# A change to a kernel

A Trainium2 kernel in raw Bass. Each change is traced through the code before it is run; then its result is given, and at the end why.

## The inputs

From the reference program:

~~~python
D_MODEL = 1024
BATCH = 1
SEQ = 256
DEPTH = 1
CHUNK = 64
HEAD_DIM = 64
N_Q_HEADS = 16
N_KV_HEADS = 2
Q_PER_KV = N_Q_HEADS // N_KV_HEADS
WINDOW = 128
WINDOW_CHUNKS = WINDOW // CHUNK
KEYS_PER_BLOCK = WINDOW_CHUNKS * CHUNK
ATTN_WIDTH = N_Q_HEADS * HEAD_DIM
KV_WIDTH = N_KV_HEADS * HEAD_DIM
LRU_WIDTH = D_MODEL
LRU_BLOCKS = 16
LRU_BLOCK_DIM = LRU_WIDTH // LRU_BLOCKS
CONV_WIDTH = 4
LRU_C = 8.0
N_EXPERTS = 32
TOP_K = 4
D_FF = D_MODEL
SWIGLU_ALPHA = 1.702
SWIGLU_LIMIT = 7.0
EXPERT_BLOCK = 256
RMS_EPS = 1e-6
N_MOD = 6
SPLITS = (ATTN_WIDTH, KV_WIDTH, KV_WIDTH, LRU_WIDTH, LRU_WIDTH, D_MODEL, D_MODEL)
PROJ_WIDTH = sum(SPLITS)
SPLIT_POINTS = tuple(int(v) for v in np.cumsum(SPLITS)[:-1])
kernel_name = "hybrid_swa_rglru_moe_block"
~~~

The reference program's inputs, by name, type and shape:

~~~text
x: float32 [1, 256, 1024]
c: float32 [1, 1024]
w_ada: float32 [1, 1024, 6144]
b_ada: float32 [1, 6144]
g_pre_mix: float32 [1, 1024]
g_post_mix: float32 [1, 1024]
w_in: float32 [1, 1024, 5376]
b_in: float32 [1, 5376]
w_conv: float32 [1, 4, 1024]
b_conv: float32 [1, 1024]
w_rg_a: float32 [1, 16, 64, 64]
b_rg_a: float32 [1, 16, 64]
w_rg_x: float32 [1, 16, 64, 64]
b_rg_x: float32 [1, 16, 64]
lru_lambda: float32 [1, 1024]
attn_sinks: float32 [1, 16]
w_br_attn: float32 [1, 1024, 1024]
w_br_lru: float32 [1, 1024, 1024]
w_mix_out: float32 [1, 1024, 1024]
g_pre_moe: float32 [1, 1024]
g_post_moe: float32 [1, 1024]
w_router: float32 [1, 1024, 32]
b_router: float32 [1, 32]
w_up: float32 [1, 32, 1024, 2048]
b_up: float32 [1, 32, 2048]
w_down: float32 [1, 32, 1024, 1024]
b_down: float32 [1, 32, 1024]
~~~

## The kernel

This version passes the check below. Parts that the changes do not touch are left out, as marked.

~~~python
from contextlib import ExitStack
import concourse.bass as bass
from concourse import mybir
F32 = mybir.dt.float32
BF16 = mybir.dt.bfloat16
I32 = mybir.dt.int32
ALU = mybir.AluOpType
ACT = mybir.ActivationFunctionType
AX = mybir.AxisListType.X
P = 128
D = 1024
KT = D // P
S = 256
TH = S // P
HEADS, HD, CHUNK = 16, 64, 64
KEYS = 3 * CHUNK
E = 32
TOPK = 4
CAP = 64
ITEMS = 48
EPS = 1e-6
ALPHA, LIMIT = 1.702, 7.0
MASKED = 1e30
BIG = 8192.0
NEG_SLOPE8 = [-8.0 * 2.0 ** (-8.0 * (h + 1) / HEADS) for h in range(HEADS)]
T_K, T_V, T_X, T_G, T_GA, T_GL, T_END = 8, 9, 10, 18, 26, 34, 42
C_BIN, C_BCONV, C_WCONV, C_BA, C_BX, C_LAM, C_END = 0, 42, 50, 82, 90, 98, 106
L_ADA0, L_IN, L_ATTN, L_LRU, L_MIX, L_END = 0, 4, 23, 25, 27, 29
IN_GROUPS = 11
RIDE = 3
BAYS = 4
SLOTS = 16
GROUPS = SLOTS // 4
T_S, T_PT, T_PV, T_RI = 18, 20, 21, 20
SPREAD = 5
LRU_SMALL = -0.85
def hybrid_block(nc, x, c, w_ada, b_ada, g_pre_mix, g_post_mix, w_in, b_in, w_conv, b_conv, w_rg_a, b_rg_a,
                 w_rg_x, b_rg_x, lru_lambda, attn_sinks, w_br_attn, w_br_lru, w_mix_out, g_pre_moe, g_post_moe,
                 w_router, b_router, w_up, b_up, w_down, b_down, out):
    with ExitStack() as ctx:
        def sb(name, shape, dt=F32):
            return ctx.enter_context(nc.sbuf_tensor(name, shape, dt))
        def sem(name):
            return ctx.enter_context(nc.semaphore(name))
# ... lines 45 to 61 left out
        hT = page_x[:, :, 3:3 + S]
        y_acc, u2 = halves(page_q), halves(page_g)
        u2T = tiles(page_u)
        scale2_b, shift2_b = page_a[:, 0:D], page_a[:, D:2 * D]
# ... lines 66 to 68 left out
        before = sb("before", [P, P])
# ... lines 70 to 87 left out
        bv_b = sb("bv_b", [P, P])
        sinks_b = sb("sinks_b", [P, HEADS])
        sink8 = sb("sink8", [P, HEADS])
        dist_i = page_a[:, 0:TH * KEYS].bitcast(I32).rearrange("p (h k) -> p h k", h=TH)
        dist = sb("dist", [P, TH, KEYS])
        sc = sb("sc", [P, 2, TH, KEYS])
        soft = sb("soft", [P, 2, 8, TH])
        pT = sb("pT", [P, 2, 3, P])
        neg8sp = sb("neg8sp", [P, KT])
        sp_t = sb("sp_t", [P, 6, KT])
        def carve(flat):
            at = [0]
            def take(*shape, rows=P, dt=F32):
                n = 1
                for w in shape:
                    n *= w
                part = flat[0:rows, at[0]:at[0] + n]
                at[0] += n
                assert at[0] <= flat.shape[1]
                if dt != F32:
                    part = part.bitcast(dt)
                return part.rearrange("p (a b) -> p a b", a=shape[0]) if len(shape) == 2 else part
            return take
        of_x = carve(page_x[:, :, :].rearrange("p k t -> p (k t)"))
        of_kz = carve(kz[:, :, :].rearrange("p k t -> p (k t)"))
        of_ga = carve(page_ga[:, :])
        of_sc = carve(sc[:, :, :, :].rearrange("p a b c -> p (a b c)"))
        w_router_sb = of_x(KT, E)
        b_down_sb = of_x(D, rows=E)
        lg, gt, eq, eq_n, mask, gate, posm = (of_x(TH, E) for _ in range(7))
        top8 = of_x(TH, 8)
        allow = of_x(TH, 4)
        b_router_b = sb("b_router_b", [P, E])
        gateT = of_kz(S, rows=E)
        posT = of_kz(S, rows=E)
        iota_i = of_kz(TH, P, dt=I32)
        iota_s = of_kz(TH, P)
        iota_n = of_kz(ITEMS, rows=E)
        item_t = of_kz(2, ITEMS, rows=E)
        key_row = of_ga(E, rows=E)
        key_col = of_ga(2, rows=E)
        place_of = of_ga(E, rows=E)
        wraps = of_ga(E, rows=E)
        expert_id = of_ga(2, rows=E)
        keys = of_ga(E, rows=E)
        rank_t = of_ga(E, rows=E)
        rank_hot = of_ga(E, rows=E)
        at_place = of_ga(E + 2, rows=E)
        ahead_of = of_ga(E + 2, rows=E)
        ahead_t = of_ga(E, rows=E)
        place = of_ga(4, rows=E)
        blocks_b = of_ga(E, rows=E)
        blocks = sb("blocks", [E, 8])
        item_sel = sb("item_sel", [3 * E, ITEMS])
        item_off = of_kz(ITEMS, rows=E)
        pos_item = sb("pos_item", [P, TH, ITEMS])
        gate_item = sb("gate_item", [P, TH, ITEMS])
        T_ID = E + 2
        tab = cols[0:1, 0:T_ID + E].bitcast(I32)
        oh = of_sc(TH, CAP)
        ohg = of_sc(TH, P)
        ohg_h = of_sc(TH, P)
        bsel = of_sc(CAP // 2, rows=3 * E, dt=BF16)
        xgT_flat = bd_a[:, 0:4, :].rearrange("p a b -> p (a b)")
        xgT = xgT_flat.rearrange("p (b j s) -> p b j s", b=4, j=2)
        actT = bd_a[:, 4:8, :].rearrange("p a b -> p (a b)")
        glu = bd_x[:, 0:4, :].rearrange("p a b -> p (a b)")
        lin = bd_x[:, 4:8, :].rearrange("p a b -> p (a b)")
        sig = mod_add[:, 0, :]
        act_sb = mod_add[:, 1, :]
        rows = mod_add[:, 2, :]
        ohgT = mod_mul[:, 0, 0:S]
        b_up_parts = mod_mul[0:3 * E, 1:3, :].rearrange("p a b -> p (a b)").bitcast(BF16)
        act_kept = page_x[:, :, :].rearrange("p k t -> p (k t)")[:, 0:2048].rearrange("p (b n) -> p b n", b=4)
        xg_tok = page_n[:, 0:512]
        scrap = halves(page_q)
        bank = [ctx.enter_context(nc.psum_tensor(f"bank{i}", [P, 512], F32)) for i in range(8)]
        proj = [bank[j][:, 0:256] for j in range(2)]
        small_in = sem("small_in")
        late_in = sem("late_in")
        x_in = sem("x_in")
        c_in = sem("c_in")
        bay_in = [sem(f"bay_in{b}") for b in range(BAYS)]
        load_used = sem("load_used")
        consts = sem("consts")
        g_chain = sem("g_chain")
        v_chain = sem("v_chain")
        a_chain = sem("a_chain")
        route_in = sem("route_in")
        numbers = sem("numbers")
        c_ready = sem("c_ready")
        csig_ready = sem("csig_ready")
        xn_ready = sem("xn_ready")
        sq_ready = sem("sq_ready")
        eps_ready = sem("eps_ready")
        root_ready = sem("root_ready")
        xT_done = sem("xT_done")
        cols_ps = sem("cols_ps")
        cols_ready = sem("cols_ready")
        mod_vec = sem("mod_vec")
        ab_ps = sem("ab_ps")
        ab_ready = sem("ab_ready")
        uT_ready = sem("uT_ready")
        uT_ready_v = sem("uT_ready_v")
        proj_done = sem("proj_done")
        proj_evac = sem("proj_evac")
# ... lines 194 to 210 left out
        lru_w = sem("lru_w")
        lru_root = sem("lru_root")
        hg_ready = sem("hg_ready")
        br_done = sem("br_done")
        br_evac = sem("br_evac")
        merged = sem("merged")
        mix_done = sem("mix_done")
        sum_ready = sem("sum_ready")
        spread_done = sem("spread_done")
        spread_copied = sem("spread_copied")
        sq1_ready = sem("sq1_ready")
        sq2_ready = sem("sq2_ready")
        x1_ready = sem("x1_ready")
        sq3_ready = sem("sq3_ready")
        yacc_done = sem("yacc_done")
        u2_ready = sem("u2_ready")
        u2T_done = sem("u2T_done")
        u2T_ready = sem("u2T_ready")
        lg_done = sem("lg_done")
        top_ready = sem("top_ready")
        gexp_ready = sem("gexp_ready")
        mask_ready = sem("mask_ready")
        pos_done = sem("pos_done")
        posm_ready = sem("posm_ready")
        posT_done = sem("posT_done")
        posT_ready = sem("posT_ready")
        blocks_ready = sem("blocks_ready")
        cum_done = sem("cum_done")
        sel_ready = sem("sel_ready")
        item_done = sem("item_done")
        tab_ready = sem("tab_ready")
        b_up_in = sem("b_up_in")
        b_up_ready = sem("b_up_ready")
        yinit_done = sem("yinit_done")
        yinit_ready = sem("yinit_ready")
        w_slot = [sem(f"w_slot{k}") for k in range(12)]
        slot_used = [sem(f"slot_used{k}") for k in range(12)]
        oh_ready = sem("oh_ready")
        ohg_half = sem("ohg_half")
        ohg_ready = sem("ohg_ready")
        bsel_ready = sem("bsel_ready")
        act_stored = sem("act_stored")
        gather_done = sem("gather_done")
        xg_copied = sem("xg_copied")
        xgT_done = sem("xgT_done")
        xg_ready = sem("xg_ready")
        ohgT_done = sem("ohgT_done")
        ohgT_ready = sem("ohgT_ready")
        glu_ready = sem("glu_ready")
        lin_ready = sem("lin_ready")
        gl_ready = sem("gl_ready")
        sig_ready = sem("sig_ready")
        act_ready = sem("act_ready")
        actT_done = sem("actT_done")
        actT_ready = sem("actT_ready")
        rows_ready = sem("rows_ready")
        comb_done = sem("comb_done")
        y_added = sem("y_added")
        out_done = sem("out_done")
        x_v = x.rearrange("b (h p) d -> (b p) h d", p=P)
        out_v = out.rearrange("b (h p) d -> (b p) h d", p=P)
        ada_v = w_ada.rearrange("l (p k) (m n) -> (l m) p k n", k=KT, m=3)
        in_v = w_in.rearrange("l (k p) n -> (l p) k n", p=P)
        square_v = {n: w.rearrange("l (k p) (c n) -> (l c) p k n", p=P, c=2)
                    for n, w in (("attn", w_br_attn), ("lru", w_br_lru), ("mix", w_mix_out))}
        up_v = w_up.rearrange("l e (k p) f -> (l e) p k f", p=P)
        down_v = w_down.rearrange("l e (q a p) f -> (l e) p q a f", p=P, a=2)
        row = lambda v: v.rearrange("l (k p) -> (l k) p", p=P)
        def loads():
            res = []
            def ada(m, b):
                res.append((bay[len(res) % BAYS].rearrange("p (k n) -> p k n", k=2), ada_v[m, :, 2 * b:2 * b + 2, :]))
# ... lines 283 to 294 left out
        def in_load(g):
            return L_IN + g + max(0, g - RIDE)
        def items_at(engine, p):
            return (engine.value_load(tab[0:1, bass.ds(p, 1)], min_val=0, max_val=ITEMS - 2),
                    engine.value_load(tab[0:1, bass.ds(p + 1, 1)], min_val=1, max_val=ITEMS - 1))
        def group(p, r):
            return ((3 * p + r) & (GROUPS - 1)) * 4
# ... lines 302 to 339 left out
            def load_step(p, turn, last=False):
                ahead = sp.value_load(tab[0:1, bass.ds(p, 1)], min_val=1, max_val=ITEMS)
                load_third(1, p, turn, ahead)
                load_third(2, p, turn, ahead)
                if not last:
                    load_third(0, p + 1, (turn + 1) % GROUPS, ahead)
# ... lines 346 to 353 left out
        def _(g):
            done = [0]
            def link(ins):
                done[0] += 1
                ins.then_inc(g_chain, 1)
                g.wait_ge(g_chain, done[0])
# ... lines 360 to 372 left out
            for bd, w in ((bd_a, w_rg_a), (bd_x, w_rg_x)):
                link(g.memset(bd[:, :, :], 0.0))
                pair = w.rearrange("l (k two) i j -> two (l i) k j", two=2)
                for f in range(2):
                    g.dma_start(bd[64 * f:64 * f + 64, :, 64 * f:64 * f + 64], pair[f]).then_inc(late_in, 16)
            g.memset(kz[:, :, :], 0.0).then_inc(consts, 1)
            g.memset(page_x[:, :, 0:3], 0.0).then_inc(consts, 1)
            link(g.memset(before[:, :], 1.0))
            g.affine_select(out=before[:, :], in_=before[:, :], compare_op=ALU.is_gt, fill=0.0, base=0,
                            pattern=[[1, P]], channel_multiplier=-1).then_inc(consts, 1)
            link(g.iota(dist_i[:, :, :], pattern=[[0, TH], [-1, KEYS]], base=CHUNK, channel_multiplier=1))
            g.tensor_copy(dist[:, :, :], dist_i[:, :, :]).then_inc(consts, 1)
            g.memset(item_sel[:, :], 0.0).then_inc(consts, 1)
            g.wait_ge(attn_ready, HEADS // 2)
            link(g.iota(iota_i[:, :, :], pattern=[[0, TH], [0, 2], [1, CAP]], base=0, channel_multiplier=0))
            link(g.tensor_copy(iota_s[:, :, :], iota_i[:, :, :]))
            link(g.iota(iota_i[0:E, 0, 0:ITEMS], pattern=[[1, ITEMS]], base=0, channel_multiplier=0))
            link(g.tensor_copy(iota_n[:, :], iota_i[0:E, 0, 0:ITEMS]))
            g.wait_ge(merged, KT)
            for dst, n, pattern, base, per in ((key_row, E, [[-1, E]], E - 1, 0), (key_col[:, 0:1], 1, [[0, 1]], E - 1, -1),
                                               (place_of, E, [[SPREAD, E]], SPREAD, 0),
                                               (expert_id, 2, [[0, 2]], 0, 1)):
                link(g.iota(iota_i[0:E, 1, 0:n], pattern=pattern, base=base, channel_multiplier=per))
                link(g.tensor_copy(dst, iota_i[0:E, 1, 0:n]))
            link(g.memset(key_row[:, 0:1], -1e5))
            link(g.memset(key_col[:, 1:2], 1.0))
            link(g.memset(key_col[0:1, 1:2], 0.0))
            link(g.iota(iota_i[0:E, 1, 0:E], pattern=[[SPREAD, E]], base=SPREAD, channel_multiplier=0))
            link(g.tensor_copy(rank_t, iota_i[0:E, 1, 0:E]))
            for j in range(1, SPREAD * E // (E - 1) + 1):
                link(g.tensor_scalar(wraps, rank_t, float(j * (E - 1)), -float(E - 1), ALU.is_ge, ALU.mult))
                link(g.tensor_tensor(place_of, place_of, wraps, ALU.add))
            g.tensor_scalar(place_of, place_of, 1.0, None, ALU.add).then_inc(numbers, 1)
            def pick_bias(i):
                return g.tensor_copy(bsel, item_sel[:, bass.ds(i, 1)].to_broadcast([3 * E, CAP]))
            g.wait_ge(tab_ready, 1)
            n_items = g.value_load(tab[0:1, E:E + 1], min_val=E, max_val=ITEMS - 1)
            pick_bias(0).then_inc(bsel_ready, 1)
            with g.Fori(0, n_items) as i:
                g.wait_ge(slot_used[7], i + 1)
                pick_bias(i + 1).then_inc(bsel_ready, 1)
        @block.scalar
        def _(a):
            for r0, src in ((C_BIN, row(b_in)), (C_BCONV, row(b_conv)),
                            (C_WCONV, w_conv.rearrange("l j (k p) -> (l j k) p", p=P)),
                            (C_BA, b_rg_a.rearrange("l (k a) j -> (l k) (a j)", a=2)),
                            (C_BX, b_rg_x.rearrange("l (k a) j -> (l k) (a j)", a=2)), (C_LAM, row(lru_lambda))):
                a.dma_start(vec_rows[r0:r0 + src.shape[0], :], src).then_inc(small_in, 16)
            a.dma_start(bv_b[:, :], b_in[:, T_V * P:T_V * P + P].to_broadcast([P, P])).then_inc(small_in, 16)
            a.dma_start(sinks_b[:, :], attn_sinks.to_broadcast([P, HEADS])).then_inc(small_in, 16)
            a.dma_start(b_router_b[:, :], b_router.to_broadcast([P, E])).then_inc(small_in, 16)
            def root(src, dst, w=1):
                a.activation(stat[:, dst:dst + w], stat[:, src:src + w], ACT.Sqrt, scale=1.0 / D, bias=eps[:, :])\
                 .then_inc(root_ready, 1)
            a.wait_ge(eps_ready, 1)
            a.wait_ge(c_in, 16)
            a.activation(c_sig[:, :], c_col[:, :], ACT.Sigmoid).then_inc(csig_ready, 1)
            a.wait_ge(x_in, 16)
            for h in range(TH):
                a.activation(page_g[:, D * h:D * h + D], x_tok[:, h, :], ACT.Square,
                             accum_out=stat[:, h:h + 1]).then_inc(sq_ready, 1)
            a.wait_ge(sq_ready, TH)
            root(0, 2, TH)
            a.wait_ge(cols_ready, 1)
            a.wait_ge(lam_in, 1)
            a.activation(sp_t[:, 0, :], sp_t[:, 1, :], ACT.Exp).then_inc(lam_exp, 1)
            a.wait_ge(xT_done, 1)
# ... lines 440 to 465 left out
            def evac_attn(tiles_d):
                for d in tiles_d:
                    a.wait_ge(br_done, d + 1)
                    a.activation(qT[:, d, :], proj[d % 2], ACT.Copy).then_inc(br_evac, 1)
            def lru_exp(half):
                ks = slice(4 * half, 4 * half + 4)
                a.wait_ge(log_a, half + 1)
                a.activation(zT[:, ks, :], rT[:, ks, :], ACT.Exp).then_inc(a_tab, 1)
            def lru_sqrt(half):
                ks = slice(4 * half, 4 * half + 4)
                a.wait_ge(lru_w, half + 1)
                a.activation(zT[:, ks, :], zT[:, ks, :], ACT.Sqrt, scale=-1.0).then_inc(lru_root, 1)
# ... lines 478 to 515 left out
            a.wait_ge(hg_ready, 1)
            a.dma_start(w_router_sb, w_router.rearrange("l (k p) e -> (l p) k e", p=P)).then_inc(route_in, 16)
            a.dma_start(b_down_sb, b_down.rearrange("l e d -> (l e) d")).then_inc(route_in, 16)
            for n, dst in enumerate((gate1_b, shift2_b, scale2_b, gate2_b)):
                a.wait_ge(spread_done, n // 2 + 1)
                for cc in range(2):
                    a.activation(dst[:, 512 * cc:512 * cc + 512], bank[2 + 2 * (n % 2) + cc][:, :], ACT.Copy)\
                     .then_inc(spread_copied, 1)
            for h in range(TH):
                c0 = 4 + 6 * h
# ... lines 526 to 537 left out
                a.activation(u2T[:, 0:4, P * h:P * h + P], bank[4 + 2 * h][:, :].rearrange("p (k t) -> p k t", t=P),
                             ACT.Copy).then_inc(u2T_ready, 1)
            a.wait_ge(top_ready, 1)
            for h in range(TH):
# ... lines 542 to 545 left out
            def sigmoid(i):
                a.wait_ge(glu_ready, i + 1)
                a.activation(sig, glu, ACT.Sigmoid, scale=ALPHA).then_inc(sig_ready, 1)
            def copy_gathered(i):
                a.wait_ge(gather_done, i + 1)
                a.activation(xg_tok, bank[2][:, :], ACT.Copy).then_inc(xg_copied, 1)
            def copy_rows(i):
                a.wait_ge(slot_used[11], i + 1)
                a.activation(rows, bank[4][:, :], ACT.Copy).then_inc(rows_ready, 1)
            with a.Fori(0, E) as p:
                first, end = items_at(a, p)
# ... lines 557 to 575 left out
            for h in range(TH):
                a.wait_ge(yacc_done, h + 1)
                a.activation(u2[:, h, :], y_acc[:, h, :], ACT.Square,
                             accum_out=stat[:, 16 + 2 * h:17 + 2 * h]).then_inc(sq3_ready, 1)
                a.wait_ge(sq3_ready, h + 1)
# ... lines 581 to 586 left out
        def _(pe):
            def landed(n):
                pe.wait_ge(bay_in[n % BAYS], 16 * (n // BAYS + 1))
# ... lines 590 to 598 left out
            def modulation(b, n, ps):
                landed(n)
                w = bay[n % BAYS].rearrange("p (k n) -> p k n", k=2)
                for k in (0, 1):
                    for j in range(4):
                        ins = pe.matmul(ps[32 * j:32 * j + 32, :], c_rep[:, 2 * b + k, :],
                                        w[:, k, 512 * j:512 * j + 512], start=(b == 0 and k == 0),
                                        stop=(b == 3 and k == 1), tile_position=(0, 32 * j))
                ins.then_inc(load_used, 1)
# ... lines 608 to 610 left out
            pe.wait_ge(cols_ready, 1)
            pe.wait_ge(mod_vec, 1)
            for b in range(4):
                ins = pe.transpose(bank[2][:, P * b:P * b + P], mod_add[:, 0, P * b:P * b + P], ident[:, :])
# ... lines 615 to 640 left out
            def scores(h):
                kv, f = h // 8, h % 2
                if h == 0:
                    pe.wait_ge(v_evac, 3)
                    pe.wait_ge(kz_ready, 3)
                    pe.wait_ge(proj_evac, T_K + 1)
                else:
                    pe.wait_ge(negm_ready, h)
                for m in range(TH):
                    ins = pe.matmul(bank[2][:, KEYS * m:KEYS * m + KEYS], qT[:, h // 2, P * m:P * m + P],
                                    kz[:, 2 * kv + f, P * m:P * m + KEYS], start=True, stop=True)
                ins.then_inc(s_done, 1)
            def turn_probs(h):
                pe.wait_ge(p_ready, h + 1)
                if h >= 1:
                    pe.wait_ge(pt_ready, 2 * h)
                for m in range(TH):
                    pe.transpose(bank[3][:, P * m:P * m + P], sc[:, h % 2, m, CHUNK:KEYS], ident[:, :])
                pe.transpose(bank[3][0:CHUNK, 2 * P:3 * P], sc[:, h % 2, 1, 0:CHUNK], ident[:, :])\
                  .then_inc(pt_done, 1)
            def values(h):
                kv, f = h // 8, h % 2
                pe.wait_ge(pt_ready, 2 * h + 2)
                if h >= 2:
                    pe.wait_ge(attn_ready, h // 2)
                o, v = bank[4][64 * f:64 * f + 64, :], slice(64 * kv, 64 * kv + 64)
                pe.matmul(o[:, 0:P], v_tok[:, 0, v], pT[:, h % 2, 0, :], start=True, stop=True)
                pe.matmul(o[:, P:2 * P], v_tok[:, 1, v], pT[:, h % 2, 1, :], start=True, stop=False)
                pe.matmul(o[:, P:2 * P], v_prev[:, v], pT[0:CHUNK, h % 2, 2, :], start=False, stop=True)\
                  .then_inc(pv_done, 1)
            def lru_gates(k):
                pe.wait_ge(xc_ready, k + 1)
                if k == 0:
                    pe.wait_ge(late_in, 16 * 9)
                if k >= 2:
                    pe.wait_ge(ri_ready, 2 * (k - 1))
                ps = bank[5 + k % 2]
                pe.matmul(ps[:, 0:256], bd_a[:, k, :], xcT[:, k, :], start=True, stop=True)
                pe.matmul(ps[:, 256:512], bd_x[:, k, :], xcT[:, k, :], start=True, stop=True).then_inc(ri_done, 1)
            for t in range(T_END):
                column_tile(t)
# ... lines 682 to 717 left out
            def spread(m):
                pe.wait_ge(mod_vec, m + 1)
                for j in range(4):
                    ins = pe.matmul(bank[2 + j][:, :], ones[32 * j:32 * j + 1, :], mod_add[32 * j:32 * j + 1, m, :],
                                    start=True, stop=True, tile_position=(32 * j, 0))
                ins.then_inc(spread_done, 1)
            pe.wait_ge(hg_ready, 1)
            spread(1)
            branch(L_LRU, geluT, KT)
            pe.wait_ge(spread_copied, 4)
            spread(2)
            pe.wait_ge(merged, KT)
            for cc in range(2):
                landed(L_MIX + cc)
            for h in range(TH):
                if h == 1:
                    pe.wait_ge(spread_copied, 8)
                for cc in range(2):
                    w = bay[(L_MIX + cc) % BAYS].rearrange("p (k n) -> p k n", k=KT)
# ... lines 737 to 742 left out
            pe.nop().then_inc(load_used, 1)
            pe.wait_ge(route_in, 32)
            for h in range(TH):
                pe.wait_ge(u2_ready, h + 1)
                for k in range(KT):
                    ins = pe.transpose(bank[4 + 2 * h + k // 4][:, P * (k % 4):P * (k % 4) + P],
                                       u2[:, h, P * k:P * k + P], ident[:, :])
                ins.then_inc(u2T_done, 1)
                pe.wait_ge(u2T_ready, 2 * h + 2)
                for k in range(KT):
                    ins = pe.matmul(bank[0][:, E * h:E * h + E], u2T[:, k, P * h:P * h + P], w_router_sb[:, k, :],
                                    start=(k == 0), stop=(k == KT - 1))
            ins.then_inc(lg_done, 1)
            pe.wait_ge(mask_ready, 1)
            pe.wait_ge(consts, 8)
            pe.matmul(bank[1][:, 0:E], before[:, :], mask[:, 0, :], start=True, stop=True)
            pe.matmul(bank[1][:, E:2 * E], before[:, :], mask[:, 1, :], start=True, stop=False)
            pe.matmul(bank[1][:, E:2 * E], ones[:, :], mask[:, 0, :], start=False, stop=True)
            pe.matmul(bank[2][0:E, 0:2], mask[:, 0, :], ones[:, 0:2], start=True, stop=False)
            pe.matmul(bank[2][0:E, 0:2], mask[:, 1, :], ones[:, 0:2], start=False, stop=True)
            pe.matmul(bank[2][0:E, E:2 * E], ones[:, 0:E], mask[:, 0, :], start=True, stop=False)
            pe.matmul(bank[2][0:E, E:2 * E], ones[:, 0:E], mask[:, 1, :], start=False, stop=True).then_inc(pos_done, 1)
            pe.wait_ge(posm_ready, 2)
            for h in range(TH):
                pe.transpose(bank[3][0:E, P * h:P * h + P], posm[:, h, :], ident[:, :])
            for h in range(TH):
                ins = pe.transpose(bank[3][0:E, S + P * h:S + P * h + P], gate[:, h, :], ident[:, :])
            ins.then_inc(posT_done, 1)
            pe.wait_ge(blocks_ready, 2)
            pe.matmul(bank[2][0:E, 2 * E:3 * E + 2], blocks_b, ahead_of, start=True, stop=True)
            pe.matmul(bank[2][0:1, 4 * E:5 * E], expert_id[:, 0:1], at_place[:, 0:E], start=True, stop=True)\
              .then_inc(cum_done, 1)
            pe.wait_ge(posT_ready, 2)
            pe.wait_ge(u2T_ready, 2 * TH)
            for h in range(TH):
                for cc in range(2):
                    ins = pe.matmul(bank[4 + 2 * h + cc][:, :], gateT[:, P * h:P * h + P],
                                    b_down_sb[:, 512 * cc:512 * cc + 512], start=True, stop=True)
            ins.then_inc(yinit_done, 1)
            pe.wait_ge(sel_ready, 1)
            for h in range(TH):
                pe.matmul(bank[1][:, 64 + ITEMS * h:64 + ITEMS * h + ITEMS], posT[:, P * h:P * h + P],
                          item_sel[0:E, :], start=True, stop=False)
                pe.matmul(bank[1][:, 64 + ITEMS * h:64 + ITEMS * h + ITEMS], ones[0:E, :], item_off[:, :],
                          start=False, stop=True)
            for h in range(TH):
                ins = pe.matmul(bank[1][:, 160 + ITEMS * h:160 + ITEMS * h + ITEMS], gateT[:, P * h:P * h + P],
                                item_sel[0:E, :], start=True, stop=True)
            ins.then_inc(item_done, 1)
            def gather():
                for h in range(TH):
                    for j in range(2):
                        ins = pe.matmul(bank[2][64 * j:64 * j + 64, :], oh[:, h, :], u2[:, h, 512 * j:512 * j + 512],
                                        start=(h == 0), stop=(h == TH - 1))
                ins.then_inc(gather_done, 1)
            def turn_gathered():
                for b in range(4):
                    ins = pe.transpose(bank[2][:, P * b:P * b + P], xg_tok[:, P * b:P * b + P], ident[:, :])
                ins.then_inc(xgT_done, 1)
            def combine(h, cc, to):
                half = slice(64 * cc, 64 * cc + 64)
                return pe.matmul(bank[to][:, :], ohgT[half, P * h:P * h + P], rows[half, :], start=True, stop=True)
            def bias(i):
                pe.wait_ge(bsel_ready, i + 1)
                for cc in range(4):
                    f = cc // 2
                    pe.matmul(bank[cc % 2][64 * f:64 * f + 64, :], bsel[:, :], b_up_parts[:, 512 * cc:512 * cc + 512],
                              start=True, stop=False, skip_group_check=True)
            def up(k, p, at):
                pe.wait_ge(w_slot[k], 16 * p + 16)
                for cc in (0, 2, 1, 3):
                    f = cc // 2
                    ins = pe.matmul(bank[cc % 2][64 * f:64 * f + 64, :], xgT[:, k % 4, k // 4, :],
                                    ring[:, at, 512 * cc:512 * cc + 512], start=False, stop=(k == KT - 1),
                                    skip_group_check=True)
                ins.then_inc(slot_used[k], 1)
            def turn_act(i):
                pe.wait_ge(act_ready, i + 1)
                for j in range(4):
                    ins = pe.transpose(bank[3][:, P * j:P * j + P], act_sb[:, P * j:P * j + P], ident[:, :])
                ins.then_inc(actT_done, 1)
            def down(j, p, at):
                q = 8 + j // 2
                if j % 2 == 0:
                    pe.wait_ge(w_slot[q], 16 * p + 16)
                off = P * (j % 4) + CAP * (j // 4)
                for cc in range(2):
                    ins = pe.matmul(bank[4][64 * cc:64 * cc + 64, :], actT[:, off:off + CAP],
                                    ring[:, at, D * (j % 2) + 512 * cc:D * (j % 2) + 512 * cc + 512],
                                    start=(j == 0), stop=(j == KT - 1))
                if j % 2:
                    ins.then_inc(slot_used[q], 1)
            def turn_hot(i):
                pe.wait_ge(ohg_ready, i + 1)
                for h in range(TH):
                    ins = pe.transpose(bank[5][:, P * h:P * h + P], ohg[:, h, :], ident[:, :])
                ins.then_inc(ohgT_done, 1)
            def expert(p, turn):
# ... lines 841 to 850 left out
                turn_gathered()
                pe.wait_ge(rows_ready, first + 1)
                pe.wait_ge(ohgT_ready, first + 1)
                pe.wait_ge(y_added, 2 * first + 1)
                combine(0, 0, 6)
                combine(0, 1, 7).then_inc(comb_done, 1)
# ... lines 857 to 859 left out
                with pe.If(first + 1 < end):
                    with pe.Fori(first + 1, end) as i:
                        pe.wait_ge(y_added, 2 * first + 3)
                        bias(i)
                        pe.wait_ge(xg_ready, i + 1)
# ... lines 865 to 868 left out
                        pe.wait_ge(xg_copied, i + 2)
                        turn_gathered()
                        turn_act(i)
                pe.wait_ge(actT_ready, first + 1)
                for j in range(KT):
                    down(j, p, down_at + j // 2)
                    if j == 5:
                        pe.wait_ge(y_added, 2 * first + 3)
                        turn_hot(first)
                with pe.If(first + 1 < end):
                    with pe.Fori(first + 1, end) as i:
                        pe.wait_ge(rows_ready, i + 1)
                        pe.wait_ge(ohgT_ready, i + 1)
                        pe.wait_ge(y_added, 2 * i + 1)
                        for cc in range(2):
                            ins = combine(0, cc, 6 + cc)
                        ins.then_inc(comb_done, 1)
                        pe.wait_ge(actT_ready, i + 1)
                        for j in range(KT):
                            down(j, p, down_at + j // 2)
                            if j == 1:
                                pe.wait_ge(y_added, 2 * i + 2)
                                for cc in range(2):
                                    ins = combine(1, cc, 6 + cc)
                                ins.then_inc(comb_done, 1)
                            if j == 3:
                                turn_hot(i)
            pe.wait_ge(tab_ready, 1)
            n_items = pe.value_load(tab[0:1, E:E + 1], min_val=E, max_val=ITEMS - 1)
            pe.wait_ge(oh_ready, 1)
            gather()
            pe.wait_ge(xg_copied, 1)
            turn_gathered()
            pe.wait_ge(yinit_ready, 4)
            pe.wait_ge(b_up_ready, 1)
            with pe.Fori(0, E // GROUPS) as turns:
                for turn in range(GROUPS):
                    expert(GROUPS * turns + turn, turn)
            pe.wait_ge(rows_ready, n_items + 1)
            pe.wait_ge(ohgT_ready, n_items + 1)
            pe.wait_ge(y_added, 2 * n_items + 1)
            for h in range(TH):
                for cc in range(2):
                    ins = combine(h, cc, 6 - 2 * h + cc)
                ins.then_inc(comb_done, 1)
        @block.vector
        def _(v):
            done = [0]
            def link(ins):
                done[0] += 1
                ins.then_inc(v_chain, 1)
                v.wait_ge(v_chain, done[0])
            stt = v.scalar_tensor_tensor
            def rstd(n, at, w=1):
                v.wait_ge(root_ready, n)
                link(v.reciprocal(stat[:, at:at + w], stat[:, at:at + w]))
            v.memset(eps[:, :], EPS).then_inc(eps_ready, 1)
            v.wait_ge(csig_ready, 1)
            link(v.tensor_tensor(c_act[:, :], c_col[:, :], c_sig[:, :], ALU.mult))
            v.tensor_copy(c_rep[:, :, :], c_act[:, :].rearrange("p (k o) -> p k o", o=1).to_broadcast([P, KT, 32]))\
             .then_inc(c_ready, 1)
            rstd(1, 2, TH)
            for h in range(TH):
                v.tensor_scalar(xn[:, h, :], x_tok[:, h, :], stat[:, 2 + h:3 + h], None, ALU.mult).then_inc(xn_ready, 1)
            v.wait_ge(cols_ps, 1)
            v.tensor_copy(cols[:, :], bank[2][:, 0:C_END]).then_inc(cols_ready, 1)
            v.wait_ge(cols_ready, 1)
# ... lines 936 to 959 left out
            def mod_group(m, ps):
                link(stt(out=mod_add[:, m, :], in0=ps, scalar=mod_one[:, m:m + 1], in1=mod_add[:, m, :],
                         op0=ALU.add, op1=ALU.add))
                v.tensor_tensor(mod_add[:, m, :], mod_add[:, m, :], mod_mul[:, m, :], ALU.mult).then_inc(mod_vec, 1)
            v.wait_ge(late_in, 16 * 9)
            v.wait_ge(load_used, 4)
# ... lines 966 to 994 left out
            def soften(h):
                b = h % 2
                v.wait_ge(s_done, h + 1)
                if h >= 2:
                    v.wait_ge(pt_done, h - 1)
                link(stt(out=sc[:, b, :, :].rearrange("p m k -> p (m k)"),
                         in0=dist[:, :, :].rearrange("p m k -> p (m k)"), scalar=NEG_SLOPE8[h],
                         in1=bank[2][:, 0:TH * KEYS], op0=ALU.mult, op1=ALU.add))
                link(v.tensor_reduce(soft[:, b, 0, :], sc[:, b, :, :], AX, ALU.max))
                link(v.tensor_scalar(soft[:, b, 1, :], soft[:, b, 0, :], sink8[:, h:h + 1], -0.125, ALU.max, ALU.mult))
                v.tensor_scalar(soft[:, b, 6, :], soft[:, b, 1, :], sinks_b[:, h:h + 1], None, ALU.add)\
                 .then_inc(negm_ready, 1)
            def normalise(h):
                b = h % 2
                v.wait_ge(exp_done, 3 * h + 3)
                link(v.tensor_tensor(soft[:, b, 4, :], soft[:, b, 2, :], soft[:, b, 3, :], ALU.add))
                link(v.reciprocal(soft[:, b, 5, :], soft[:, b, 4, :]))
                for m in range(TH):
                    ins = v.tensor_scalar(sc[:, b, m, :], sc[:, b, m, :], soft[:, b, 5, m:m + 1], None, ALU.mult)
                    if m == 0:
                        link(ins)
                    else:
                        ins.then_inc(p_ready, 1)
# ... lines 1018 to 1064 left out
            for q in range(KT, 2 * KT):
# ... lines 1066 to 1069 left out
                v.tensor_tensor(glT[:, d, :], glT[:, d, :], gaT[:, d, :], ALU.add).then_inc(merged, 1)
            v.wait_ge(mod_vec, 3)
            v.wait_ge(b_up_in, 16)
            for j in range(3):
# ... lines 1074 to 1077 left out
                else:
                    v.tensor_copy(part, b_up_raw).then_inc(b_up_ready, 1)
            v.wait_ge(spread_copied, 8)
            for h in range(TH):
                c0 = 4 + 6 * h
# ... lines 1083 to 1092 left out
                link(stt(out=u2[:, h, :], in0=x_tok[:, h, :], scalar=stat[:, c0 + 5:c0 + 6], in1=scale2_b,
                         op0=ALU.mult, op1=ALU.mult))
                v.tensor_tensor(u2[:, h, :], u2[:, h, :], shift2_b, ALU.add).then_inc(u2_ready, 1)
                v.wait_ge(u2T_done, h + 1)
                v.tensor_copy(u2T[:, 4:8, P * h:P * h + P], bank[5 + 2 * h][:, :].rearrange("p (k t) -> p k t", t=P))\
                 .then_inc(u2T_ready, 1)
            both = lambda col: col.to_broadcast([P, TH, E])
            v.wait_ge(lg_done, 1)
# ... lines 1101 to 1111 left out
            link(stt(out=eq, in0=eq_n, scalar=float(TOPK), in1=eq, op0=ALU.is_le, op1=ALU.mult))
            v.tensor_tensor(mask, gt, eq, ALU.add).then_inc(mask_ready, 1)
            v.wait_ge(mask_ready, 1)
            v.wait_ge(gexp_ready, TH)
            link(v.tensor_tensor(gate[:, :, :], gate[:, :, :], mask[:, :, :], ALU.mult))
            link(v.tensor_reduce(allow[:, :, 0], gate[:, :, :], AX, ALU.add))
            link(v.reciprocal(allow[:, :, 1], allow[:, :, 0]))
            v.tensor_tensor(gate, gate, both(allow[:, :, 1:2]), ALU.mult).then_inc(posm_ready, 1)
            v.wait_ge(pos_done, 1)
            flat = lambda t: t[:, :, :].rearrange("p h e -> p (h e)")
            link(stt(out=flat(posm), in0=bank[1][:, 0:2 * E], scalar=BIG, in1=flat(mask), op0=ALU.add, op1=ALU.mult))
            v.tensor_scalar(flat(posm), flat(posm), -BIG, None, ALU.add).then_inc(posm_ready, 1)
            link(v.tensor_copy(blocks[:, 4:6], bank[2][0:E, 0:2]))
            link(v.tensor_scalar(blocks[:, 0:2], blocks[:, 4:6], float(CAP), 1.0, ALU.is_gt, ALU.add))
            link(stt(out=blocks[:, 0:2], in0=blocks[:, 4:6], scalar=2.0 * CAP, in1=blocks[:, 0:2],
                     op0=ALU.is_gt, op1=ALU.add))
            stt(out=blocks[:, 0:2], in0=blocks[:, 4:6], scalar=3.0 * CAP, in1=blocks[:, 0:2],
                op0=ALU.is_gt, op1=ALU.add).then_inc(blocks_ready, 1)
            v.wait_ge(numbers, 1)
            link(stt(out=place[:, 0:1], in0=blocks[:, 4:5], scalar=float(E), in1=key_col[:, 0:1],
                     op0=ALU.mult, op1=ALU.add))
            link(stt(out=keys, in0=bank[2][0:E, E:2 * E], scalar=float(E), in1=key_row, op0=ALU.mult, op1=ALU.add))
            link(v.tensor_scalar(rank_t, keys, place[:, 0:1], None, ALU.is_gt))
            link(v.tensor_reduce(place[:, 1:2], rank_t, AX, ALU.add))
            link(v.tensor_scalar(rank_hot, iota_n[:, 0:E], place[:, 1:2], None, ALU.is_equal))
            link(stt(out=rank_t, in0=rank_hot, scalar=key_col[:, 1:2], in1=place_of, op0=ALU.mult, op1=ALU.mult))
            link(v.tensor_reduce(place[:, 2:3], rank_t, AX, ALU.add))
            link(v.tensor_scalar(at_place, iota_n[:, 0:E + 2], place[:, 2:3], None, ALU.is_equal))
            link(v.tensor_scalar(ahead_of, iota_n[:, 0:E + 2], place[:, 2:3], None, ALU.is_gt))
            v.wait_ge(blocks_ready, 1)
            v.tensor_copy(blocks_b, blocks[:, 0:1].to_broadcast([E, E])).then_inc(blocks_ready, 1)
            v.wait_ge(posT_done, 1)
            v.tensor_copy(posT[:, :], bank[3][0:E, 0:S]).then_inc(posT_ready, 1)
            v.tensor_copy(gateT[:, :], bank[3][0:E, S:2 * S]).then_inc(posT_ready, 1)
            v.wait_ge(cum_done, 1)
            link(v.tensor_tensor(ahead_t, at_place[:, 0:E], bank[2][0:E, 2 * E:3 * E], ALU.mult))
            link(v.tensor_reduce(blocks[:, 2:3], ahead_t, AX, ALU.add))
            link(v.tensor_tensor(blocks[:, 6:7], blocks[:, 2:3], blocks[:, 0:1], ALU.add))
            link(v.tensor_scalar(item_t[:, 0, :], iota_n[:, :], blocks[:, 2:3], None, ALU.is_ge))
            link(v.tensor_scalar(item_t[:, 1, :], iota_n[:, :], blocks[:, 6:7], None, ALU.is_lt))
            for j in range(3):
                link(v.tensor_tensor(item_sel[E * j:E * j + E, :], item_t[:, 0, :], item_t[:, 1, :], ALU.mult))
            link(v.tensor_scalar(item_t[:, 0, :], iota_n[:, :], blocks[:, 2:3], -float(CAP), ALU.subtract, ALU.mult))
            stt(out=item_off[:, :], in0=item_t[:, 0, :], scalar=BIG, in1=item_sel[0:E, :],
                op0=ALU.add, op1=ALU.mult).then_inc(sel_ready, 1)
            v.wait_ge(item_done, 1)
            link(v.tensor_scalar(pos_item[:, :, :].rearrange("p h i -> p (h i)"), bank[1][:, 64:64 + TH * ITEMS],
                                 -BIG, None, ALU.add))
            link(v.tensor_copy(gate_item[:, :, :].rearrange("p h i -> p (h i)"), bank[1][:, 160:160 + TH * ITEMS]))
            link(v.tensor_copy(tab[:, 0:E + 2], bank[2][0:1, 2 * E:3 * E + 2]))
            v.tensor_copy(tab[:, T_ID:T_ID + E], bank[2][0:1, 4 * E:5 * E]).then_inc(tab_ready, 1)
            v.wait_ge(tab_ready, 1)
            n_items = v.value_load(tab[0:1, E:E + 1], min_val=E, max_val=ITEMS - 1)
            def add_half(h, n, banks=(6, 7)):
                v.wait_ge(comb_done, n)
                for cc in range(2):
                    part = y_acc[:, h, 512 * cc:512 * cc + 512]
                    ins = v.tensor_tensor(part, part, bank[banks[cc]][:, :], ALU.add)
                return ins
            def same_slot(dst, width, i):
                return v.tensor_tensor(dst, iota_s[:, :, 0:width],
                                       pos_item[:, :, bass.ds(i, 1)].to_broadcast([P, TH, width]), ALU.is_equal)
            same_slot(oh, CAP, 0).then_inc(oh_ready, 1)
            v.wait_ge(yinit_done, 1)
            for h in range(TH):
                for cc in range(2):
                    v.tensor_copy(y_acc[:, h, 512 * cc:512 * cc + 512], bank[4 + 2 * h + cc][:, :])\
                     .then_inc(yinit_ready, 1)
            v.memset(rows, 0.0).then_inc(rows_ready, 1)
            v.memset(ohgT, 0.0).then_inc(ohgT_ready, 1)
            v.wait_ge(yinit_ready, 4)
            v.memset(lin[:, 0:1], 0.0).then_inc(y_added, 1)
            v.wait_ge(xgT_done, 1)
            v.tensor_copy(xgT_flat, bank[2][:, :]).then_inc(xg_ready, 1)
            two = lambda b, o: b[:, o:512:2]
            def activate(i):
                same_slot(oh, CAP, i + 1).then_inc(oh_ready, 1)
                v.wait_ge(slot_used[7], i + 1)
                for b in range(2):
                    ins = v.tensor_scalar(glu[:, 256 * b:256 * b + 256], two(bank[b], 0), LIMIT, None, ALU.min)
                ins.then_inc(glu_ready, 1)
                for b in range(2):
                    ins = v.tensor_scalar(lin[:, 256 * b:256 * b + 256], two(bank[b], 1), LIMIT, -LIMIT,
                                          ALU.min, ALU.max)
                ins.then_inc(lin_ready, 1)
                v.wait_ge(glu_ready, i + 1)
                v.wait_ge(lin_ready, i + 1)
                stt(out=lin, in0=lin, scalar=1.0, in1=glu, op0=ALU.add, op1=ALU.mult).then_inc(gl_ready, 1)
                v.wait_ge(gl_ready, i + 1)
                v.wait_ge(sig_ready, i + 1)
                v.tensor_tensor(act_sb, lin, sig, ALU.mult).then_inc(act_ready, 1)
                v.wait_ge(xgT_done, i + 2)
                v.tensor_copy(xgT_flat, bank[2][:, :]).then_inc(xg_ready, 1)
            def gated_hot(i):
                same_slot(ohg_h, P, i).then_inc(ohg_half, 1)
                v.wait_ge(ohg_half, i + 1)
                v.tensor_tensor(ohg, ohg_h, gate_item[:, :, bass.ds(i, 1)].to_broadcast([P, TH, P]), ALU.mult)\
                 .then_inc(ohg_ready, 1)
            def copy_hot(i):
                v.wait_ge(ohgT_done, i + 1)
                v.tensor_copy(ohgT, bank[5][:, 0:S]).then_inc(ohgT_ready, 1)
            with v.Fori(0, E) as p:
                first, end = items_at(v, p)
                activate(first)
                add_half(0, 2 * first + 1).then_inc(y_added, 1)
                add_half(1, 2 * first + 2, (5, 0)).then_inc(y_added, 1)
                with v.If(first + 1 < end):
                    with v.Fori(first + 1, end) as i:
# ... lines 1220 to 1222 left out
                with v.If(first + 1 < end):
                    with v.Fori(first + 1, end) as i:
                        gated_hot(i)
                        for h in range(TH):
                            add_half(h, 2 * i + h + 1).then_inc(y_added, 1)
                        copy_hot(i)
            for h in range(TH):
                add_half(h, 2 * n_items + h + 1, (6 - 2 * h, 7 - 2 * h)).then_inc(yacc_done, 1)
            for h in range(TH):
                rstd(6 + h, 17 + 2 * h)
                link(stt(out=y_acc[:, h, :], in0=y_acc[:, h, :], scalar=stat[:, 17 + 2 * h:18 + 2 * h], in1=gate2_b,
                         op0=ALU.mult, op1=ALU.mult))
                v.tensor_tensor(x_tok[:, h, :], x_tok[:, h, :], y_acc[:, h, :], ALU.add).then_inc(x1_ready, 1)
_INS = ["x", "c", "w_ada", "b_ada", "g_pre_mix", "g_post_mix", "w_in", "b_in", "w_conv", "b_conv", "w_rg_a", "b_rg_a",
        "w_rg_x", "b_rg_x", "lru_lambda", "attn_sinks", "w_br_attn", "w_br_lru", "w_mix_out", "g_pre_moe",
        "g_post_moe", "w_router", "b_router", "w_up", "b_up", "w_down", "b_down"]
_OUTS = [((1, S, D), "float32")]
def kernel(**inputs):
# ... lines 1241 to 1246 left out
    for name in _INS:
        a = _np.ascontiguousarray(inputs[name])
        arrays[f"in_{name}_dram"] = a
        args.append(nc.dram_tensor(f"in_{name}_dram", a.shape, _mybir.dt.from_np(a.dtype), kind="ExternalInput").ap())
    for i, (shape, dtype) in enumerate(_OUTS):
        dt = _mybir.dt.from_np(_np.dtype(dtype))
        args.append(nc.dram_tensor(f"out_{i}_dram", shape, dt, kind="ExternalOutput").ap())
# ... lines 1254 to 1257 left out
~~~

## The check

Each version is built for the chip and then run in the instruction-level simulator with its race detector on. The run must end, and the outputs must be finite and agree with the reference within bounds. A version can fail by a data race, a semaphore race, a deadlock, NaN or inf, wrong values, a read of memory that it has not written, or a refusal by the build. The simulator fills memory that was never written with NaN and refuses most reads of bytes that still belong to an earlier tile. The race detector takes semaphore waits and drains, with what follows from them, as order. Queue order serves between TensorE's matmuls and transposes, except in the row-tile case below; on another engine it does not order a compute instruction's write after an earlier compute instruction's read, whatever the distance. It also counts as data races, when nothing orders them, two engines on one PSUM bank and 32-partition quadrant, reads included; two matmuls from different row tiles of one tiling mode into one bank and quadrant; and two Pool instructions in which different Q7 cores both read or both write the same 16 partitions, the cores being counted from each operand's start partition. A wait on an engine's compute instruction covers its earlier compute instructions. Most reads of SBUF or PSUM bytes last written under another tensor's name are refused, padding included.

## Change 1, to the kernel above

~~~diff
--- before.py
+++ after.py
@@ -118,7 +118,6 @@
         top8 = of_x(TH, 8)
         allow = of_x(TH, 4)
         b_router_b = sb("b_router_b", [P, E])
-        gateT = of_kz(S, rows=E)
         posT = of_kz(S, rows=E)
         iota_i = of_kz(TH, P, dt=I32)
         iota_s = of_kz(TH, P)
@@ -157,6 +156,7 @@
         act_sb = mod_add[:, 1, :]
         rows = mod_add[:, 2, :]
         ohgT = mod_mul[:, 0, 0:S]
+        gateT = ohgT[0:E, :]
         b_up_parts = mod_mul[0:3 * E, 1:3, :].rearrange("p a b -> p (a b)").bitcast(BF16)
         act_kept = page_x[:, :, :].rearrange("p k t -> p (k t)")[:, 0:2048].rearrange("p (b n) -> p b n", b=4)
         xg_tok = page_n[:, 0:512]
@@ -241,8 +241,7 @@
         tab_ready = sem("tab_ready")
         b_up_in = sem("b_up_in")
         b_up_ready = sem("b_up_ready")
-        yinit_done = sem("yinit_done")
-        yinit_ready = sem("yinit_ready")
+        hot_zeroed = sem("hot_zeroed")
         w_slot = [sem(f"w_slot{k}") for k in range(12)]
         slot_used = [sem(f"slot_used{k}") for k in range(12)]
         oh_ready = sem("oh_ready")
@@ -403,6 +402,20 @@
                 link(g.tensor_scalar(wraps, rank_t, float(j * (E - 1)), -float(E - 1), ALU.is_ge, ALU.mult))
                 link(g.tensor_tensor(place_of, place_of, wraps, ALU.add))
             g.tensor_scalar(place_of, place_of, 1.0, None, ALU.add).then_inc(numbers, 1)
+            g.wait_ge(mod_vec, 3)
+            g.memset(ohgT, 0.0).then_inc(hot_zeroed, 1)
+            g.wait_ge(spread_copied, 8)
+            link(g.memset(rows, 0.0))
+            g.wait_ge(route_in, 32)
+            link(g.tensor_copy(rows[0:E, :], b_down_sb[:, 0:512]))
+            g.tensor_copy(rows[64:64 + E, :], b_down_sb[:, 512:D]).then_inc(rows_ready, 1)
+            g.wait_ge(rows_ready, 1)
+            g.wait_ge(u2_ready, TH)
+            g.memset(y_acc, 0.0).then_inc(y_added, 1)
+            g.wait_ge(y_added, 1)
+            g.wait_ge(posT_ready, 2)
+            g.tensor_copy(ohgT[64:64 + E, :], gateT).then_inc(ohgT_ready, 1)
+            g.wait_ge(ohgT_ready, 1)
             def pick_bias(i):
                 return g.tensor_copy(bsel, item_sel[:, bass.ds(i, 1)].to_broadcast([3 * E, CAP]))
             g.wait_ge(tab_ready, 1)
@@ -773,12 +786,6 @@
             pe.matmul(bank[2][0:1, 4 * E:5 * E], expert_id[:, 0:1], at_place[:, 0:E], start=True, stop=True)\
               .then_inc(cum_done, 1)
             pe.wait_ge(posT_ready, 2)
-            pe.wait_ge(u2T_ready, 2 * TH)
-            for h in range(TH):
-                for cc in range(2):
-                    ins = pe.matmul(bank[4 + 2 * h + cc][:, :], gateT[:, P * h:P * h + P],
-                                    b_down_sb[:, 512 * cc:512 * cc + 512], start=True, stop=True)
-            ins.then_inc(yinit_done, 1)
             pe.wait_ge(sel_ready, 1)
             for h in range(TH):
                 pe.matmul(bank[1][:, 64 + ITEMS * h:64 + ITEMS * h + ITEMS], posT[:, P * h:P * h + P],
@@ -899,7 +906,6 @@
             gather()
             pe.wait_ge(xg_copied, 1)
             turn_gathered()
-            pe.wait_ge(yinit_ready, 4)
             pe.wait_ge(b_up_ready, 1)
             with pe.Fori(0, E // GROUPS) as turns:
                 for turn in range(GROUPS):
@@ -1142,7 +1148,8 @@
             v.tensor_copy(blocks_b, blocks[:, 0:1].to_broadcast([E, E])).then_inc(blocks_ready, 1)
             v.wait_ge(posT_done, 1)
             v.tensor_copy(posT[:, :], bank[3][0:E, 0:S]).then_inc(posT_ready, 1)
-            v.tensor_copy(gateT[:, :], bank[3][0:E, S:2 * S]).then_inc(posT_ready, 1)
+            v.wait_ge(hot_zeroed, 1)
+            v.tensor_copy(gateT, bank[3][0:E, S:2 * S]).then_inc(posT_ready, 1)
             v.wait_ge(cum_done, 1)
             link(v.tensor_tensor(ahead_t, at_place[:, 0:E], bank[2][0:E, 2 * E:3 * E], ALU.mult))
             link(v.tensor_reduce(blocks[:, 2:3], ahead_t, AX, ALU.add))
@@ -1172,15 +1179,6 @@
                 return v.tensor_tensor(dst, iota_s[:, :, 0:width],
                                        pos_item[:, :, bass.ds(i, 1)].to_broadcast([P, TH, width]), ALU.is_equal)
             same_slot(oh, CAP, 0).then_inc(oh_ready, 1)
-            v.wait_ge(yinit_done, 1)
-            for h in range(TH):
-                for cc in range(2):
-                    v.tensor_copy(y_acc[:, h, 512 * cc:512 * cc + 512], bank[4 + 2 * h + cc][:, :])\
-                     .then_inc(yinit_ready, 1)
-            v.memset(rows, 0.0).then_inc(rows_ready, 1)
-            v.memset(ohgT, 0.0).then_inc(ohgT_ready, 1)
-            v.wait_ge(yinit_ready, 4)
-            v.memset(lin[:, 0:1], 0.0).then_inc(y_added, 1)
             v.wait_ge(xgT_done, 1)
             v.tensor_copy(xgT_flat, bank[2][:, :]).then_inc(xg_ready, 1)
             two = lambda b, o: b[:, o:512:2]
~~~

### Trace

1. Hunks in order.
 - `gateT` leaves the kz carve, so `posT`, `iota_i`, `iota_s`, `iota_n`, `item_t`, `item_off` move down by 256 columns.
 - `gateT = ohgT[0:E, :]` now lies in `mod_mul[0:32, 0, 0:256]`.
 - Semaphores `yinit_done` and `yinit_ready` go; `hot_zeroed` comes.
 - Pool gains: memset `ohgT`, memset `rows`, two copies of `b_down_sb` into `rows`, memset `y_acc`, a copy of `gateT` into `ohgT[64:96]`, with increments on `hot_zeroed`, `rows_ready`, `y_added`, `ohgT_ready`.
 - TensorE loses four matmuls into banks 4 to 7, `wait_ge(u2T_ready, 2 * TH)` and `wait_ge(yinit_ready, 4)`.
 - VectorE waits `hot_zeroed` before writing `gateT`, and loses the `y_acc` copies, the two memsets and the first `y_added`.

2. Does the initial combine compute the same thing? The first expert runs `combine(0, 0, 6)` and `combine(0, 1, 7)`: `ohgT[0:64, 0:128]` against `rows[0:64]`, and `ohgT[64:128]` against `rows[64:128]`. Rows 0:32 of `rows` hold `b_down[:, 0:512]`, rows 64:96 hold `b_down[:, 512:1024]`; `ohgT` holds gateT at 0:32 and 64:96, zeros elsewhere. The product is gateT.T @ b_down for each half of the columns, which the deleted matmuls gave. VectorE's first `add_half(0, 2 * first + 1)` and `add_half(1, 2 * first + 2, (5, 0))` add it to the zeroed `y_acc`. The h=1 combine is in the elided part of `expert`, but the banks 5 and 0 appear in `add_half`. The values agree.

3. Is the operand of `posT` and `item_sel` legal together with the new `gateT`? `matmul(bank[1][...], gateT[:, ...], item_sel[0:E, :])` has both at partitions 0:32. Legal. Its rows 0:32 are the tile row 0 as earlier.

4. Does the Pool wait for `mod_mul` free? `wait_ge(mod_vec, 3)`: `mod_group` for each m writes `mod_mul`-derived products; the increment is on the last reader of `mod_mul[:, m, :]`. After three, all mod groups are done, and `mod_mul[:, 0, :]` has been read. The order of groups is hidden, but count three covers all three. `b_up_parts` uses `mod_mul[0:96, 1:3]`, disjoint from slot 0. Is the ident or another user of `mod_mul[:,0]` printed? None. Closed.

5. Is `rows` = `mod_add[:, 2, :]` free? Its readers are `spread(2)` on TensorE (`mod_add[32j:32j+1, 2, :]`) and VectorE's own group. `spread_copied` reaches 8 only after ScalarE copied the four destinations of both spreads; each ScalarE copy waits `spread_done >= n // 2 + 1`, thus 2, after spread(2). The wait `spread_copied >= 8` covers it. Does something else read `mod_add[:, 2, :]`? `mod_add` slot 0 is read by transposes, printed for slot 0; slot 1 by spread(1). Closed.

6. `b_down_sb` is in page_x; `route_in >= 32` covers both loads, each 16, both counted in full. Pool copies at partitions 0:32 → 0:32 and 0:32 → 64:96. The second moves across partitions on GpSimd: the input starts at partition 0 and the output at 64. The input is read by cores 0 and 1, the output written by cores 4 and 5, or the cores counted from each operand's start partition. Race condition: two Pool instructions in which different cores both read or both write the same 16 partitions. The memset `rows` over 0:128 is linked before. The first copy writes `rows[0:32]`, no link between it and the second, which writes `rows[64:96]`: different bytes. Both read `b_down_sb[0:32]`, by the same cores 0 and 1 from each operand's start partition. No clash. `rows_ready` on the second covers the first.

7. `act_kept` overlays page_x columns 0:2048. When is it first written? In the elided parts of expert or ScalarE, after the first expert starts, where TensorE must have waited `rows_ready >= first + 1`... or before. `w_router_sb` takes 256 columns, `b_down_sb` columns 256:1280, inside 0:2048. Formerly the last reader of `b_down_sb` was the yinit matmul, ordered before `yinit_ready`, which TensorE waited on. Now Pool reads `b_down_sb`, ahead of `rows_ready`, and Pool waits it before `bsel_ready`. ScalarE's or another engine's write of `act_kept` stands behind an up pass needing `bias(i)` or `bsel_ready`, and Pool's `pick_bias(0)` is later than `wait_ge(rows_ready, 1)`. Any act store follows `up`, hence `bsel_ready`. Closed.

8. `y_acc` = halves(page_q), and `scrap` = halves(page_q) too. Who uses `page_q` before? `scrap` is likely the square scratch in the elided ScalarE or VectorE lines before u2 is ready, and `qT` may be there as well. Pool waits `u2_ready >= TH`, incremented by VectorE's last shift add, which follows the whole norm chain for both h through `stat` values. The ScalarE squares must have supplied `stat` through root_ready, so the scratch writes finished. TensorE's qT reads precede the merge. Does anything write `scrap` afterwards? The gate exps with `gexp_ready` use `gate`; nothing printed uses `scrap`. Closed as far as printed.

9. `memset(y_acc, 0.0)`: operand `y_acc` passed without slicing; `halves(...)` returns a view, as `memset(lin[:, 0:1])` and `v.memset(rows, 0.0)` pass views. `rows` and `ohgT` are APs too. Legal.

10. Semaphore counts. `rows_ready`: Pool's one increment, then ScalarE's `copy_rows`, i + 2 afterwards. Here a semaphore race needs different increments able to meet one wait. ScalarE's first `copy_rows` waits `slot_used[11] >= 1`, after `down` in TensorE, after `rows_ready >= first + 1`. So ordered. `y_added`: Pool's 1, then VectorE's first add waits `comb_done >= 1`, after TensorE's `y_added >= 1`. `ohgT_ready`: VectorE's `copy_hot` increments after `ohgT_done`, after `turn_hot`, which follows `ohgT_ready >= first + 1` on TensorE. Pool's own wait `y_added >= 1` could be met only by Pool. Closed.

11. `hot_zeroed`: VectorE waits it before `gateT`. Pool reaches it after `numbers`, then `mod_vec >= 3`, earlier on VectorE. Pool's `wait_ge(posT_ready, 2)` follows VectorE's copy, which needs only `hot_zeroed`. VectorE's `numbers` wait is before too. No cycle: `u2_ready`, `spread_copied`, `route_in` do not depend on Pool there. The copy into `ohgT[64:96]` from `ohgT[0:32]` overwrites zeros of the memset: core k memset 64:96 by cores 4 and 5; the copy is counted from each operand's start. Output starts at 64, so cores 4 and 5, same as memset. It also reads 0:32, written by VectorE. Ordering memset to copy: through `hot_zeroed`, VectorE, `posT_ready`, so it is ordered.

12. Carve neighbours: is kz free of readers when moved iota parts are written? They write after `attn_ready >= HEADS // 2`, all attention done, so kz's reads by scores are over. `item_t` and others move within the same region. `iota_i[0:E, 1, ...]` and the rest stay in one carve. Does `of_kz` alias old tensor names? All carve from kz's one tensor, initialised by the memset. Alignment is 4 bytes throughout. Closed.

13. Removed waits. TensorE lost `u2T_ready >= 4` before writing banks 4 to 7. Who reads those banks then? ScalarE reads `bank[4 + 2h]`, VectorE reads `bank[5 + 2h]`; TensorE still waits `u2T_ready >= 2h + 2` inside the router loop for h=1, which is 4. Closed. `yinit_ready >= 4` ordered the yinit reads, which are gone, before combine in 6 and 7. Bank 4 is next written by `down`, bank 5 by `turn_hot`. The last readers before are the u2T copies. Closed.

14. VectorE reading `y_acc` after Pool's memset: through `y_added` → TensorE → `comb_done`. VectorE writes `lin` and `glu` alone, without the removed memset of `lin`; `activate` writes all 512 columns. `ohgT` overwritten by `copy_hot` after combine on TensorE and after Pool's read: Pool's copy increments `ohgT_ready`. Does `item_done` matmul reading `gateT` finish before? It precedes on TensorE in order. Closed.

15. Is `ohgT` read by TensorE's gateT matmul while Pool writes 64:96? Disjoint partitions. Pool shares no PSUM. `blocks_b` and `place` in page_ga are untouched.

16. Pool's late chain: does the increase delay `pick_bias` into a cycle? `tab_ready` from VectorE needs `item_done`, TensorE needs `sel_ready`, `posT_ready`. No dependence on Pool past `hot_zeroed`. Closed.

17. Forecast: no step fails. The riskiest new access is Pool's `rows`/`ohgT` overlay on `mod_add`/`mod_mul`, closed by `g.wait_ge(spread_copied, 8)` and `g.wait_ge(mod_vec, 3)`. What remains is the hidden lines of `expert` and the page_q users; a pass is expected.

Verdict before the run: it passes the check (chance of passing: 77 in 100).

### Result

The version passed the check.

## Why change 1 passed

A near version failed with a data race:

~~~text
RaceCondition: Serialization hazard (Pool instruction with Q7 core 0 writing SBUF partitions 64-79 then Pool instruction with Q7 core 4 writing SBUF partitions 64-79): the earlier instruction is Pool instruction #63 and engine Pool is only synchronized with Pool instructions through #62 when the current instruction issues; two Q7 cores both reading, or both writing, the same 16 SBUF partitions at the same time can corrupt data and hang the Pool engine (seen on trn2 hardware). Make the Pool engine wait for the earlier instruction's completion before it issues the current one.
Earlier instruction:
[cut]
~~~

From that version to this one:

~~~diff
--- before.py
+++ after.py
@@ -410,8 +410,11 @@
             link(g.tensor_copy(rows[0:E, :], b_down_sb[:, 0:512]))
             g.tensor_copy(rows[64:64 + E, :], b_down_sb[:, 512:D]).then_inc(rows_ready, 1)
+            g.wait_ge(rows_ready, 1)
             g.wait_ge(u2_ready, TH)
             g.memset(y_acc, 0.0).then_inc(y_added, 1)
+            g.wait_ge(y_added, 1)
             g.wait_ge(posT_ready, 2)
             g.tensor_copy(ohgT[64:64 + E, :], gateT).then_inc(ohgT_ready, 1)
+            g.wait_ge(ohgT_ready, 1)
             def pick_bias(i):
                 return g.tensor_copy(bsel, item_sel[:, bass.ds(i, 1)].to_broadcast([3 * E, CAP]))
~~~

The easiest place to break is Pool's new run of writes with mixed start partitions. In a Pool instruction the Q7 cores are counted from the operand's start partition. A copy into `rows[64:64 + E, :]` or `ohgT[64:64 + E, :]` therefore writes partitions 64-79 with core 0, while `g.memset(y_acc, 0.0)`, starting at partition 0, writes them with core 4. That the tensors differ does not matter.

The near version's message names this hazard: core 0, then core 4, both writing 64-79, with Pool synchronized only through the instruction before the earlier one. The part of it shown does not name the lines. Likely the earlier one is the copy into `rows[64:64 + E, :]`: the copy just before it is linked, which fits "#62", and the `y_acc` memset follows. The added `g.wait_ge(rows_ready, 1)` orders that pair.

By the same rule `g.wait_ge(y_added, 1)` separates the memset (core 4) from the copy into `ohgT[64:64 + E, :]` (core 0). `g.wait_ge(ohgT_ready, 1)` separates that copy from `pick_bias(0)`, whose 96-partition `bsel` output puts core 4 on 64-79. Versions lacking only one of these waits: not run. The deciding rule comes from the check's text and the message; the Trainium skill's GPSIMD page agrees that consecutive Pool instructions are no barrier between cores.

On a chip. No chip run of this version is shown, and a pass in the simulator leaves that open.

The trace in hindsight. The pass was foreseen, but no step closed the deciding risk: no step asked whether the three added Pool self-waits keep different Q7 cores apart.

Step 11 is false: "Output starts at 64, so cores 4 and 5, same as memset". Counted from the start they are cores 0 and 1. Step 6 left both counts open, and its "no link between it and the second" is false: the copy into `rows[0:E, :]` is wrapped in `link(...)`, so Pool waits for it before the second copy. Step 11's "which needs only `hot_zeroed`" is also false: `v.wait_ge(posT_done, 1)` precedes that copy.

Step 13's "bank 5 by `turn_hot`" as next writer is false: `add_half(1, 2 * first + 2, (5, 0))` reads a combine there, and `turn_hot(first)` waits `y_added` at 2 * first + 3, after that add.

Steps 2, 4, 7 and 8 rest partly on left-out lines (`expert`, the modulation, `act_kept` and `page_q` users); the pass settles those doubts for the simulator.

To carry over. When Pool instructions with operands starting at different partitions are added, count the Q7 cores from each operand's start and check that a completion wait or an explicit drain separates every pair whose different cores write, or read, the same 16 partitions, even in different tensors.
